# A change to a kernel

A Trainium2 kernel in Tile for eight cores. Each change is traced through the code before it is run; then its result is given, and at the end why.

## The inputs

From the reference program:

~~~python
D_MODEL = 1024
BATCH = 1
SEQ = 2048
DEPTH = 1
DEC_BATCH = 1
DEC_SEQ = 2048
PAST_LEN = 128
HEAD_DIM = 64
N_HEADS = 8
N_KV_HEADS = 2
Q_PER_KV = N_HEADS // N_KV_HEADS
ATTN_WIDTH = N_HEADS * HEAD_DIM
KV_WIDTH = N_KV_HEADS * HEAD_DIM
N_FGROUPS = 8
FGROUP_DIM = 64
F_WIDTH = N_FGROUPS * FGROUP_DIM
MIX_WIDTH = ATTN_WIDTH + F_WIDTH
IN_WIDTH = ATTN_WIDTH + 2 * KV_WIDTH + ATTN_WIDTH + F_WIDTH + F_WIDTH
PLE_DIM = 256
GRID_W = 64
Q_BLOCK = 128
ROPE_THETA = 10000.0
EPS = 1e-6
kernel_name = "hybrid_gqa_fnet_encoder"
_drawn_inputs = setup_float32
def setup_float32(seed: int = 0) -> dict:
    key = jax.random.key(0)
    ks = jax.random.split(key, 16)
    f32 = jnp.float32
    nrm = lambda k, shape, s: jax.random.normal(k, shape, f32) * s
    return {
        "x_prompt": nrm(ks[0], (BATCH, SEQ, D_MODEL), 1.0),
        "x_sample": nrm(ks[1], (DEC_BATCH, DEC_SEQ, D_MODEL), 1.0),
        "p_prompt": nrm(ks[2], (DEPTH, BATCH, SEQ, PLE_DIM), 1.0),
        "p_sample": nrm(ks[3], (DEPTH, DEC_BATCH, DEC_SEQ, PLE_DIM), 1.0),
        "g_norm": 1.0 + nrm(ks[4], (DEPTH, D_MODEL), 0.02),
        "w_in": nrm(ks[5], (DEPTH, D_MODEL, IN_WIDTH), D_MODEL ** -0.5),
        "g_q": 1.0 + nrm(ks[6], (DEPTH, HEAD_DIM), 0.02),
        "g_k": 1.0 + nrm(ks[7], (DEPTH, HEAD_DIM), 0.02),
        "w_fmix": nrm(ks[8], (DEPTH, N_FGROUPS, FGROUP_DIM, FGROUP_DIM), FGROUP_DIM ** -0.5),
        "w_out": nrm(ks[9], (DEPTH, MIX_WIDTH, D_MODEL), MIX_WIDTH ** -0.5),
        "g_ple": 1.0 + nrm(ks[10], (DEPTH, D_MODEL), 0.02),
        "w_ple_gate": nrm(ks[11], (DEPTH, D_MODEL, D_MODEL), D_MODEL ** -0.5),
        "w_ple": nrm(ks[12], (DEPTH, PLE_DIM, D_MODEL), PLE_DIM ** -0.5),
        "g_final": 1.0 + nrm(ks[13], (D_MODEL,), 0.02),
    }
def setup_float32(seed=0):
    import zlib
    import numpy as np
    out = dict(_drawn_inputs(seed))
    spreads = {}
    factors = {'g_norm': 7.738,
     'g_q': 8.0,
     'g_k': 8.0,
     'g_ple': 64.0,
     'g_final': 7.503,
     'p_prompt': 2.987,
     'p_sample': 2.979,
     'w_ple_gate': 4.461,
     'w_ple': 2.982}
    for name, (base, spread) in spreads.items():
        noise = np.random.default_rng([zlib.crc32(name.encode()), seed]).standard_normal(out[name].shape)
        drawn = base * np.exp(spread * noise) if base else spread * noise
        out[name] = __import__('jax').numpy.asarray(drawn.astype(out[name].dtype))
    for name, factor in factors.items():
        out[name] = (out[name] * factor).astype(out[name].dtype)
    return out
def setup_inputs():
    return {k: jnp.asarray(v).astype(jnp.bfloat16) for k, v in setup_float32(0).items()}
~~~

## The kernel

This version passes the check below.

~~~python
import numpy as np
import concourse.bass as bass
import concourse.tile as tile
from concourse import mybir
from concourse.libnrt import (
    TRN2_NUM_CORES_PER_NODE,
    PhysicalAddress,
    get_dma_mask_from_physical,
    logical_to_physical_core_id,
)
F16 = mybir.dt.float16
F32 = mybir.dt.float32
BF16 = mybir.dt.bfloat16
ALU = mybir.AluOpType
ACTF = mybir.ActivationFunctionType
AX = mybir.AxisListType
GROUP = [list(range(8))]
N, D, EPS = 2048, 1024, 1e-6
def input_shard_spec():
    return {}
def _tables():
    rows = N // 64
    inv = 10000.0 ** (-np.arange(16, dtype=np.float64) / 16)
    row = np.repeat(np.arange(rows), 64)[:, None] * inv[None]
    col = np.tile(np.arange(64), rows)[:, None] * inv[None]
    ang = np.concatenate([row, row, col, col], -1)
    cos, sin = np.cos(ang), np.sin(ang)
    sgn = np.where((np.arange(64) // 16) % 2 == 0, -1.0, 1.0)
    sin = sin * sgn
    rope = np.zeros((8, 128, 2, 2, 64), np.float16)
    i = np.arange(128)
    for j in range(8):
        for ab, tok in enumerate((128 * j + i, 1920 - 128 * j + i)):
            rope[j, :, ab, 0] = cos[tok]
            rope[j, :, ab, 1] = sin[tok]
    cs = np.zeros((8, 128, 8, 2, 129), np.float16)
    cx = np.zeros((8, 8, 2, 129), np.float16)
    sc = 1.0 / np.sqrt(N)
    for j in range(8):
        k = 128 * j + np.arange(129)
        for r in range(8):
            n = 128 * r + i
            th = 2 * np.pi * ((n[:, None] * k[None]) % N) / N
            cs[j, :, r, 0] = np.cos(th) * sc
            cs[j, :, r, 1] = np.sin(th) * sc
            th = 2 * np.pi * (((1920 - 128 * r) * k) % N) / N
            cx[j, r, 0] = np.cos(th) * sc
            cx[j, r, 1] = np.sin(th) * sc
    ch = np.zeros((64, 3, 4, 128), np.float16)
    nq = np.zeros((64, 8, 8), np.float16)
    cp = np.arange(64)
    for s in range(4):
        for c in range(32):
            a = 2 * np.pi * ((c * cp) % 64) / 64
            ch[:, 0, s, 32 * s + c] = np.cos(a) / 16
            ch[:, 1, s, 32 * s + c] = np.sin(a) / 16
            ch[:, 2, s, 32 * s + c] = -np.sin(a) / 16
    for g in range(8):
        nq[:, g, g] = np.where(cp % 2 == 0, 1.0, -1.0) / 16
    return rope, cs, cx, ch, nq, np.eye(128, dtype=np.float16)
def _senders():
    node = TRN2_NUM_CORES_PER_NODE
    plans = []
    for parity in (0, 1):
        phys = [logical_to_physical_core_id(lg, parity, trn_type="TRN2") for lg in range(node)]
        plans.append({ps: (lg % 8, phys[lg - lg % 8], get_dma_mask_from_physical(ps, phys[lg - lg % 8])) for lg, ps in enumerate(phys)})
    return plans
def kernel(tc, ins, outs):
    nc = tc.nc
    rope_d, cs_d, cx_d, ch_d, nq_d, id_d = [nc.inline_tensor(t, name=f"tbl{i}") for i, t in enumerate(_tables())]
    xs = [ins["x_prompt"], ins["x_sample"]]
    ps = [ins["p_prompt"], ins["p_sample"]]
    w_in = ins["w_in"][0].rearrange("(a p) c -> p a c", p=128)
    j = nc.sync.partition_id()
    offs = [j * 128, j * (-128) + 1920]
    from contextlib import ExitStack
    es = ExitStack()
    with es:
        P = es.enter_context(tc.tile_pool(name="persist", bufs=1))
        DR = es.enter_context(tc.tile_pool(name="dr", bufs=1, space=bass.MemoryType.DRAM))
        PS = es.enter_context(tc.tile_pool(name="ps", bufs=1, space=bass.MemoryType.PSUM))
        WK = es.enter_context(tc.tile_pool(name="wk", bufs=2))
        st = ExitStack()
        S1 = st.enter_context(tc.tile_pool(name="s1", bufs=1))
        W1 = st.enter_context(tc.tile_pool(name="w1", bufs=2))
        def misc(shape, dt=F32):
            return PS.tile(shape, dt, tag="m", bufs=1, name="m")
        def big(shape, dt=F32):
            return PS.tile(shape, dt, tag="S", bufs=3, name="S")
        us = S1.tile([128, 4, 1024], F16, name="us")
        ue = S1.tile([128, 8, 2, 128], F16, name="ue")
        uo = S1.tile([128, 8, 2, 128], F16, name="uo")
        wf = S1.tile([128, 8, 512], BF16, name="wf")
        wkv = S1.tile([128, 8, 256], BF16, name="wkv")
        wfc = S1.tile([128, 8, 520], F16, name="wfc")
        wq = S1.tile([128, 8, 512], BF16, name="wq")
        uT = S1.tile([128, 8, 512], F16, name="uT")
        wga = S1.tile([128, 8, 512], BF16, name="wga")
        wgf = S1.tile([128, 8, 512], BF16, name="wgf")
        ident = P.tile([128, 128], F16, name="ident")
        nc.scalar.dma_start(out=ident[:], in_=id_d[:, :])
        gn = P.tile([128, 8], BF16, name="gn")
        nc.scalar.dma_start(out=gn[:], in_=ins["g_norm"][0].rearrange("(a p) -> p a", p=128))
        xr = P.tile([128, 4, 1024], BF16, name="xr")
        for s in range(2):
            for ab in range(2):
                nc.sync.dma_start(out=xr[:, s * 2 + ab], in_=xs[s][0, bass.ds(offs[ab], 128), :])
        nc.sync.dma_start(out=wkv[:], in_=w_in[:, :, 512:768])
        rope = S1.tile([128, 2, 2, 64], F16, name="rope")
        nc.sync.dma_start(out=rope[:], in_=rope_d[bass.ds(j, 1)].rearrange("o p a b c -> (o p) a b c"))
        gqk = P.tile([128, 2, 64], BF16, name="gqk")
        nc.scalar.dma_start(out=gqk[:, 0], in_=ins["g_q"][0].partition_broadcast(128))
        nc.scalar.dma_start(out=gqk[:, 1], in_=ins["g_k"][0].partition_broadcast(128))
        nc.sync.dma_start(out=wf[:], in_=w_in[:, :, 1280:1792])
        nc.sync.dma_start(out=wq[:], in_=w_in[:, :, 0:512])
        pT = P.tile([128, 2, 512], BF16, name="pT")
        for s in range(2):
            for ab in range(2):
                b = s * 2 + ab
                nc.sync.dma_start_transpose(out=pT[:, :, b * 128:(b + 1) * 128], in_=ps[s][0, 0, bass.ds(offs[ab], 128), :])
        nc.sync.dma_start(out=wga[:], in_=w_in[:, :, 768:1280])
        gple = P.tile([128, 8], BF16, name="gple")
        wfm = P.tile([64, 8, 64], BF16, name="wfm")
        cht = P.tile([64, 3, 4, 128], F16, name="cht")
        nqt = P.tile([64, 8, 8], F16, name="nqt")
        cst = P.tile([128, 8, 2, 129], F16, name="cst")
        cxt = P.tile([8, 2, 129], F16, name="cxt")
        mhalf = P.tile([128, 16], F32, name="mhalf")
        nc.gpsimd.memset(mhalf[:], -0.5)
        mone = P.tile([128, 16], F32, name="mone")
        nc.gpsimd.memset(mone[:], -1.0)
        kvs = S1.tile([128, 1032], F16, name="kvs")
        kva = P.tile([128, 8, 1032], F16, name="kva")
        gs = S1.tile([128, 2, 520], F16, name="gs")
        gall = P.tile([128, 8, 1040], F16, name="gall")
        vview = kvs[:, 512:1032].rearrange("p (b k c) -> p b k c", b=4, k=2)
        nc.gpsimd.memset(vview[:, :, :, 64:65], 2.0)
        wv = wf[:].rearrange("p a (g c) -> p a g c", g=8)
        cosv = wfc[:, :, 0:256].rearrange("p a (g c) -> p a g c", g=8)
        sinv = wfc[:, :, 264:520].rearrange("p a (g c) -> p a g c", g=8)
        nc.gpsimd.memset(sinv[:, :, :, 0:1], 0.0)
        ones = S1.tile([128, 512], BF16, name="ones")
        nc.vector.memset(ones[:], 0.0)
        gn32 = P.tile([128, 8], F32, name="gn32")
        nc.vector.tensor_copy(out=gn32[:], in_=gn[:])
        qz = P.tile([128, 8, 512], F16, name="qz")
        region = tc.manual_schedule(engines={mybir.EngineType.PE, mybir.EngineType.DVE, mybir.EngineType.Activation, mybir.EngineType.Pool})
        region.__enter__()
        wup = misc([128, 512])
        for _ in range(14):
            nc.tensor.matmul(wup[:], lhsT=ones[:, 0:128], rhs=ones[:], start=True, stop=True)
        ssx = P.tile([128, 4], F32, name="ssx")
        m4 = P.tile([128, 4], F32, name="m4")
        r4 = P.tile([128, 4], F32, name="r4")
        jx = S1.tile([128, 2, 1024], BF16, name="jx")
        def square(b, eng):
            if eng is nc.scalar:
                nc.scalar.activation(out=jx[:, 0], in_=xr[:, b], func=ACTF.Square, accum_out=ssx[:, b:b + 1])
            else:
                nc.vector.scalar_tensor_tensor(out=jx[:, 1], in0=xr[:, b], scalar=1.0, in1=xr[:, b], op0=ALU.mult, op1=ALU.mult, accum_out=ssx[:, b:b + 1])
        def rnorm(s):
            c = slice(2 * s, 2 * s + 2)
            nc.vector.tensor_scalar(out=m4[:, c], in0=ssx[:, c], scalar1=1.0 / D, scalar2=EPS, op0=ALU.mult, op1=ALU.add)
            nc.gpsimd.tensor_tensor(out=r4[:, c], in0=m4[:, c], in1=mhalf[:, 0:2], op=ALU.pow)
        def scale(s):
            for b in (2 * s, 2 * s + 1):
                nc.vector.tensor_scalar(out=us[:, b], in0=xr[:, b], scalar1=r4[:, b:b + 1], scalar2=None, op0=ALU.mult)
        pxs = {}
        def trans(s):
            px = big([128, 8, 2, 128], F16)
            for ab in range(2):
                for a in range(8):
                    nc.tensor.transpose(px[:, a, ab], us[:, 2 * s + ab, a * 128:(a + 1) * 128], ident[:])
            pxs[s] = px
        def evac(s):
            px = pxs[s]
            for a in range(8):
                o, i = uT[:, a, s * 256:(s + 1) * 256], px[:, a].rearrange("p b t -> p (b t)")
                if a >= 4:
                    nc.scalar.activation(out=o, in_=i, func=ACTF.Copy, scale=gn32[:, a:a + 1])
                else:
                    nc.vector.tensor_scalar(out=o, in0=i, scalar1=gn32[:, a:a + 1], scalar2=None, op0=ALU.mult)
        tab = S1.tile([128, 2, 2, 2, 64], F16, name="tab")
        v = lambda a: a.rearrange("p (k h c) -> p k h c", k=2, h=2)
        def tabs(t):
            for ab in range(2):
                nc.vector.tensor_tensor(out=tab[:, t, ab, 0], in0=rope[:, ab, 0], in1=gqk[:, t], op=ALU.mult)
                nc.vector.tensor_tensor(out=v(tab[:, t, ab, 1]), in0=v(rope[:, ab, 1]), in1=v(gqk[:, t])[:, :, ::-1], op=ALU.mult)
        pks = {}
        def kvmm(s):
            pk = big([128, 2, 256])
            for ab in range(2):
                for a in range(8):
                    nc.tensor.matmul(pk[:, ab], lhsT=uT[:, a, s * 256 + ab * 128:s * 256 + ab * 128 + 128], rhs=wkv[:, a], start=a == 0, stop=a == 7)
            pks[s] = pk
        rot = lambda a: a.rearrange("p n (k h c) -> p n k h c", k=2, h=2)[:, :, :, ::-1]
        kst = {}
        def knorm(s):
            pkk = pks[s][:, :, 0:128]
            sq = W1.tile([128, 4, 64], F32, tag="ksq", name="ksq")
            nc.scalar.activation(out=sq[:].rearrange("p (b h) c -> p b (h c)", b=2), in_=pkk, func=ACTF.Square)
            nc.scalar.copy(out=vview[:, 2 * s:2 * s + 2, :, 0:64], in_=pks[s][:, :, 128:256].rearrange("p b (h c) -> p b h c", h=2))
            kr = W1.tile([128, 4, 64], F16, tag="kr", name="kr")
            nc.vector.tensor_copy(out=kr[:].rearrange("p (b h) c -> p b (h c)", b=2), in_=pkk)
            ss = W1.tile([128, 4], F32, tag="kss", name="kss")
            nc.vector.tensor_reduce(out=ss[:], in_=sq[:], axis=AX.X, op=ALU.add)
            nc.vector.tensor_scalar(out=ss[:], in0=ss[:], scalar1=1.0 / 64, scalar2=EPS, op0=ALU.mult, op1=ALU.add)
            rs = W1.tile([128, 4], F32, tag="krs", name="krs")
            nc.gpsimd.tensor_tensor(out=rs[:], in0=ss[:], in1=mhalf[:, 0:4], op=ALU.pow)
            kt1 = W1.tile([128, 4, 64], F16, tag="kt1", name="kt1")
            kt2 = W1.tile([128, 4, 64], F16, tag="kt2", name="kt2")
            for ab in range(2):
                bs = slice(ab * 2, ab * 2 + 2)
                nc.vector.tensor_tensor(out=kt1[:, bs], in0=kr[:, bs], in1=tab[:, 1, ab, 0].unsqueeze(1).to_broadcast([128, 2, 64]), op=ALU.mult)
                nc.vector.tensor_tensor(out=rot(kt2[:, bs])[:, :, :, ::-1], in0=rot(kr[:, bs]), in1=v(tab[:, 1, ab, 1]).unsqueeze(1).to_broadcast([128, 2, 2, 2, 16]), op=ALU.mult)
            nc.vector.tensor_tensor(out=kt1[:], in0=kt1[:], in1=kt2[:], op=ALU.add)
            kst[s] = kt1, rs
        def kfin(s):
            kt1, rs = kst[s]
            kn = W1.tile([128, 4, 64], F16, tag="kn", name="kn")
            nc.vector.tensor_tensor(out=kn[:], in0=kt1[:], in1=rs[:].unsqueeze(2).to_broadcast([128, 4, 64]), op=ALU.mult)
            pt = misc([128, 2, 128], F16)
            for b in range(2):
                nc.tensor.transpose(pt[:, b], kn[:, b * 2:b * 2 + 2].rearrange("p h c -> p (h c)"), ident[:])
            nc.vector.tensor_copy(out=kvs[:, s * 256:s * 256 + 256].rearrange("p (b t) -> p b t", b=2), in_=pt[:])
        def fold_w(aa, e):
            for a in aa:
                e.tensor_tensor(out=cosv[:, a, :, 1:32], in0=wv[:, a, :, 1:32], in1=wv[:, a, :, 63:32:-1], op=ALU.add)
                e.tensor_tensor(out=sinv[:, a, :, 1:32], in0=wv[:, a, :, 1:32], in1=wv[:, a, :, 63:32:-1], op=ALU.subtract)
        def fold_u(s):
            A = uT[:, :, s * 256:s * 256 + 128]
            B = uT[:, :, s * 256 + 128:s * 256 + 256]
            nc.vector.tensor_tensor(out=ue[:, :, s, 1:128], in0=A[:, :, 1:128], in1=B[:, :, 127:0:-1], op=ALU.add)
            nc.vector.tensor_tensor(out=uo[:, :, s, 1:128], in0=A[:, :, 1:128], in1=B[:, :, 127:0:-1], op=ALU.subtract)
            nc.vector.tensor_copy(out=ue[:, :, s, 0:1], in_=A[:, :, 0:1])
            nc.vector.tensor_copy(out=uo[:, :, s, 0:1], in_=A[:, :, 0:1])
        def gmm(s):
            pg = big([128, 2, 512])
            for t, (u_, lo, n_) in enumerate(((ue, 0, 264), (uo, 264, 256))):
                for a in range(8):
                    nc.tensor.matmul(pg[:, t, 0:n_], lhsT=u_[:, a, s], rhs=wfc[:, a, lo:lo + n_], start=a == 0, stop=a == 7)
                nc.scalar.copy(out=gs[:, s, lo:lo + n_], in_=pg[:, t, 0:n_])
        gx = S1.tile([2, 520], F16, name="gx")
        def gxmm():
            px = big([2, 2, 512])
            for t, (lo, n_) in enumerate(((0, 264), (264, 256))):
                for a in range(8):
                    nc.tensor.matmul(px[:, t, 0:n_], lhsT=uT[:, a, 128::256], rhs=wfc[:, a, lo:lo + n_], start=a == 0, stop=a == 7)
                c = nc.scalar.copy(out=gx[:, lo:lo + n_], in_=px[:, t, 0:n_])
            return c
        def q(b, pq):
            for a in range(8):
                nc.tensor.matmul(pq[:], lhsT=uT[:, a, b * 128:(b + 1) * 128], rhs=wq[:, a], start=a == 0, stop=a == 7)
                if a % 2:
                    yield 526
            qr = W1.tile([128, 8, 64], F16, tag="qr", name="qr")
            qsq = W1.tile([128, 8, 64], F32, tag="qsq", bufs=1, name="qsq")
            nc.scalar.activation(out=qsq[:], in_=pq[:].rearrange("p (h c) -> p h c", h=8), func=ACTF.Square)
            nc.scalar.copy(out=qr[:], in_=pq[:].rearrange("p (h c) -> p h c", h=8))
            qss = W1.tile([128, 8], F32, tag="qss", name="qss")
            nc.vector.tensor_reduce(out=qss[:], in_=qsq[:], axis=AX.X, op=ALU.add)
            nc.vector.tensor_scalar(out=qss[:], in0=qss[:], scalar1=64 * EPS, scalar2=None, op0=ALU.add)
            qrs = W1.tile([128, 8], F32, tag="qrs", name="qrs")
            nc.gpsimd.tensor_tensor(out=qrs[:], in0=qss[:], in1=mhalf[:, 0:8], op=ALU.pow)
            qt1 = W1.tile([128, 8, 64], F16, tag="qt1", name="qt1")
            qt2 = W1.tile([128, 8, 64], F16, tag="qt2", name="qt2")
            nc.vector.tensor_tensor(out=qt1[:], in0=qr[:], in1=tab[:, 0, b % 2, 0].unsqueeze(1).to_broadcast([128, 8, 64]), op=ALU.mult)
            nc.vector.tensor_tensor(out=rot(qt2[:])[:, :, :, ::-1], in0=rot(qr[:]), in1=v(tab[:, 0, b % 2, 1]).unsqueeze(1).to_broadcast([128, 8, 2, 2, 16]), op=ALU.mult)
            nc.vector.tensor_tensor(out=qt1[:], in0=qt1[:], in1=qt2[:], op=ALU.add)
            yield 1400
            qn = W1.tile([128, 4, 2, 64], F16, tag="qn", name="qn")
            for kv in range(2):
                nc.vector.tensor_tensor(out=qn[:, :, kv], in0=qt1[:, kv * 4:kv * 4 + 4], in1=qrs[:, kv * 4:kv * 4 + 4].unsqueeze(2).to_broadcast([128, 4, 64]), op=ALU.mult)
            pt = misc([128, 4, 128], F16)
            for p in range(4):
                nc.tensor.transpose(pt[:, p], qn[:, p].rearrange("p h c -> p (h c)"), ident[:])
            for kv in range(2):
                nc.vector.tensor_copy(out=qz[kv * 64:kv * 64 + 64, kv * 4:kv * 4 + 4, b * 128:(b + 1) * 128], in_=pt[kv * 64:kv * 64 + 64])
            yield 280
        def run(gen):
            for _ in gen:
                pass
        square(0, nc.scalar)
        square(1, nc.vector)
        rnorm(0)
        square(2, nc.scalar)
        square(3, nc.vector)
        scale(0)
        trans(0)
        rnorm(1)
        tabs(1)
        scale(1)
        evac(0)
        trans(1)
        kvmm(0)
        nc.gpsimd.memset(qz[64:128, 0:4], 0.0)
        evac(1)
        kvmm(1)
        knorm(0)
        fold_u(0)
        kfin(0)
        knorm(1)
        fold_w((0, 1), nc.vector)
        fold_w((4, 5, 6), nc.gpsimd)
        kfin(1)
        fold_w((2, 3, 7), nc.vector)
        nc.vector.tensor_copy(out=cosv[:, :, :, 0], in_=wv[:, :, :, 0])
        nc.vector.tensor_copy(out=wfc[:, :, 256:264], in_=wv[:, :, :, 32])
        fold_u(1)
        nc.gpsimd.memset(qz[0:64, 4:8], 0.0)
        gxd = DR.tile([8, 2, 520], F16, name="gxd")
        with tc.collective(replica_groups=GROUP, shared_outs=[kva[:], gall[:], gxd[:]], sems=3) as cc:
            i0 = cc.remote_dma_broadcast_einops(kva[:], kvs[:], remote_sem=cc.sems[0], repeat="R p f -> S p R f")
            gmm(0)
            gmm(1)
            lastc = gxmm()
            tabs(0)
            i1 = cc.remote_dma_broadcast_einops(gall[:], gs[:].rearrange("p s c -> p (s c)"), remote_sem=cc.sems[1], repeat="R p f -> S p R f")
            i2 = cc.remote_dma_broadcast_einops(gxd[:], gx[:], remote_sem=cc.sems[2], repeat="R p f -> S R p f")
            with tc.issue_after(lastc.ins):
                nc.scalar.dma_start(out=wgf[:], in_=w_in[:, :, 1792:2304])
                nc.scalar.dma_start(out=wfm[:], in_=ins["w_fmix"][0].rearrange("g c d -> c g d"))
                nc.scalar.dma_start(out=cht[:], in_=ch_d[:, :, :, :])
                nc.scalar.dma_start(out=nqt[:], in_=nq_d[:, :, :])
                nc.scalar.dma_start(out=gple[:], in_=ins["g_ple"][0].rearrange("(a p) -> p a", p=128))
            cc.wait_inc(cc.sems[0], i0, acquire=[kva[:]])
            cc.wait_inc(cc.sems[1], i1, acquire=[gall[:]])
            cc.wait_inc(cc.sems[2], i2, acquire=[gxd[:]])
        gxa = P.tile([8, 2, 520], F16, name="gxa")
        nc.sync.dma_start(out=gxa[:], in_=gxd[:])
        nc.sync.dma_start(out=cst[:], in_=cs_d[bass.ds(j, 1)].rearrange("o p r t k -> (o p) r t k"))
        nc.sync.dma_start(out=cxt[:], in_=cx_d[bass.ds(j, 1)].rearrange("o r t k -> (o r) t k"))
        qs = []
        for b in range(4):
            g_ = q(b, big([128, 512]))
            for _ in range(5):
                next(g_)
            qs.append(g_)
            if b:
                run(qs[b - 1])
        run(qs[3])
        gas = P.tile([128, 4, 512], F16, name="gas")
        gfs = P.tile([128, 4, 512], F16, name="gfs")
        def silu2(pp, dst):
            th = WK.tile([128, 512], F16, tag="th", name="th")
            nc.scalar.activation(out=th[:], in_=pp[:], func=ACTF.Tanh, scale=0.5)
            nc.vector.scalar_tensor_tensor(out=dst, in0=th[:], scalar=1.0, in1=pp[:], op0=ALU.add, op1=ALU.mult)
        def ga(b):
            pp = misc([128, 512])
            for a in range(8):
                nc.tensor.matmul(pp[:], lhsT=uT[:, a, b * 128:(b + 1) * 128], rhs=wga[:, a], start=a == 0, stop=a == 7)
                if a % 2:
                    yield 526
            silu2(pp, gas[:, b])
        def gf(g):
            pp = misc([128, 512])
            for a in range(8):
                nc.tensor.matmul(pp[:], lhsT=wgf[:, a, g * 128:(g + 1) * 128], rhs=uT[:, a], start=a == 0, stop=a == 7)
                if a % 2:
                    yield 526
            silu2(pp, gfs[:, g])
        wc = P.tile([128, 3, 4, 128], F16, name="wc")
        wn = P.tile([8, 4, 128], F16, name="wn")
        mixT = P.tile([128, 8, 512], F16, name="mixT")
        def fprep():
            for t in range(3):
                pw = misc([128, 8, 64])
                for g in range(8):
                    nc.tensor.matmul(pw[:, g], lhsT=cht[:, t, g % 4], rhs=wfm[:, g], start=True, stop=True)
                nc.scalar.copy(out=wc[:, t], in_=pw[:].rearrange("p (a g) c -> p a (g c)", a=4))
                yield 300
            pw = misc([8, 8, 64])
            for g in range(8):
                nc.tensor.matmul(pw[:, g], lhsT=nqt[:, g], rhs=wfm[:, g], start=True, stop=True)
            nc.scalar.copy(out=wn[:], in_=pw[:].rearrange("p (a g) c -> p a (g c)", a=4))
            yield 300
        def dft(s):
            ut = WK.tile([128, 5, 129], F16, tag="ut", name="ut")
            for m, (lo, n_, cs_) in enumerate(((0, 128, 0), (128, 128, 0), (256, 8, 0), (264, 128, 1), (392, 128, 1))):
                pu = misc([128, 129])
                for r in range(8):
                    nc.tensor.matmul(pu[0:n_], lhsT=gall[:, r, s * 520 + lo:s * 520 + lo + n_], rhs=cst[:, r, cs_], start=r == 0, stop=False)
                nc.tensor.matmul(pu[0:n_], lhsT=gxa[:, s, lo:lo + n_], rhs=cxt[:, cs_], start=False, stop=True)
                nc.scalar.copy(out=ut[0:n_, m], in_=pu[0:n_])
                yield 620
            for g in range(4):
                pm = misc([128, 256])
                for ab in range(2):
                    kk = slice(0, 128) if ab == 0 else slice(128, 0, -1)
                    o = pm[:, ab * 128:(ab + 1) * 128]
                    nc.tensor.matmul(o, lhsT=wc[:, 0, g], rhs=ut[:, g // 2, kk], start=True, stop=False)
                    nc.tensor.matmul(o, lhsT=wc[:, 2 - ab, g], rhs=ut[:, 3 + g // 2, kk], start=False, stop=False)
                    nc.tensor.matmul(o, lhsT=wn[:, g], rhs=ut[0:8, 2, kk], start=False, stop=True)
                nc.vector.tensor_tensor(out=mixT[:, 4 + g, s * 256:(s + 1) * 256], in0=pm[:], in1=gfs[:, g, s * 256:(s + 1) * 256], op=ALU.mult)
                yield 420
        negm = P.tile([128, 4, 8, 2], F32, name="negm")
        heads = [0, 4, 1, 5, 2, 6, 3, 7]
        groups = [heads[0:2], heads[2:3], heads[3:5], heads[5:6], heads[6:8]]
        ats = {}
        def combine(b, gi, O):
            grp = groups[gi]
            nh = len(grp)
            i0 = heads.index(grp[0])
            at = ats[b]
            Ob = WK.tile([128, nh, 2, 65], F32, tag=f"Ob{nh}", name="Ob")
            nc.scalar.copy(out=Ob[:], in_=O)
            w = WK.tile([128, nh, 4], F32, tag=f"w{nh}", name="w")
            nc.scalar.activation(out=w[:, :, 1], in_=wd[:, b, i0:i0 + nh], func=ACTF.Exp)
            nc.gpsimd.tensor_tensor(out=Ob[:, :, 0], in0=Ob[:, :, 0], in1=w[:, :, 1:2].to_broadcast([128, nh, 65]), op=ALU.mult)
            nc.gpsimd.tensor_tensor(out=Ob[:, :, 0], in0=Ob[:, :, 0], in1=Ob[:, :, 1], op=ALU.add)
            nc.gpsimd.tensor_tensor(out=w[:, :, 2], in0=Ob[:, :, 0, 64], in1=mone[:, 0:nh], op=ALU.pow)
            nc.gpsimd.tensor_tensor(out=Ob[:, :, 1, 0:64], in0=Ob[:, :, 0, 0:64], in1=w[:, :, 2:3].to_broadcast([128, nh, 64]), op=ALU.mult)
            for hi, h in enumerate(grp):
                nc.gpsimd.tensor_tensor(out=at[:, h * 64:(h + 1) * 64], in0=Ob[:, hi, 1, 0:64], in1=gas[:, b, h * 64:(h + 1) * 64], op=ALU.mult)
        def mixt(b):
            pt = misc([128, 4, 128], F16)
            for i in range(4):
                nc.tensor.transpose(pt[:, i], ats[b][:, i * 128:(i + 1) * 128], ident[:])
            nc.vector.tensor_copy(out=mixT[:, 0:4, b * 128:(b + 1) * 128], in_=pt[:])
            yield 280
        wd = P.tile([128, 4, 8], F32, name="wd")
        Oall = PS.tile([128, 3, 2, 65], F32, tag="O", bufs=1, name="O")
        units = [(b, gi, hi, h, hf) for b in range(4) for gi, grp in enumerate(groups) for hi, h in enumerate(grp) for hf in range(2)]
        Os = {}
        prts = {}
        pend = []
        LAG = 5
        F2 = {}
        def qk(u):
            b, gi, hi, h, hf = units[u]
            s = b // 2
            i = heads.index(h)
            S = big([128, 1024])
            for c in range(2):
                r0 = hf * 4 + c * 2
                nc.tensor.matmul(S[:, c * 512:(c + 1) * 512].rearrange("p (r t) -> p r t", r=2), lhsT=qz[:, h, b * 128:(b + 1) * 128], rhs=kva[:, r0:r0 + 2, s * 256:(s + 1) * 256], start=True, stop=True)
            nm = negm[:, b, i, hf:hf + 1]
            nc.vector.tensor_reduce(out=nm, in_=S[:], axis=AX.X, op=ALU.max, negate=True)
            if hf == 1:
                nc.vector.tensor_tensor(out=nm, in0=nm, in1=negm[:, b, i, 0:1], op=ALU.min)
                nc.gpsimd.tensor_tensor(out=wd[:, b, i:i + 1], in0=nm, in1=negm[:, b, i, 0:1], op=ALU.subtract)
            pr = WK.tile([128, 1024], F16, tag="pr", bufs=4, name="pr")
            nc.scalar.activation(out=pr[:], in_=S[:], func=ACTF.Exp, bias=nm, scale=1.0)
            prT = WK.tile([128, 8, 128], F16, tag="prT", bufs=5, name="prT")
            nc.sync.dma_start_transpose(out=prT[:], in_=pr[:])
            prts[u] = prT
        def pv(u):
            b, gi, hi, h, hf = units[u]
            s, kv = b // 2, h // 4
            nh = len(groups[gi])
            if hi == 0 and hf == 0:
                if gi == 0:
                    ats[b] = WK.tile([128, 512], F16, tag="at", name="at")
                Os[b, gi] = Oall[:, 0:2] if nh == 2 else Oall[:, 2:3]
            O = Os[b, gi]
            prT = prts.pop(u)
            for t in range(8):
                r, t2 = hf * 4 + t // 2, t % 2
                v0 = 512 + (s * 2 + t2) * 130 + kv * 65
                nc.tensor.matmul(O[:, hi, hf], lhsT=prT[:, t], rhs=kva[:, r, v0:v0 + 65], start=t == 0, stop=t == 7)
            if hi == nh - 1 and hf == 1:
                combine(b, gi, O)
                if gi == len(groups) - 1:
                    pend.append((u + LAG + 4, mixt(b)))
        def load2():
            st.close()
            S2 = es.enter_context(tc.tile_pool(name="s2", bufs=1, reuse_waits="tile"))
            F2["W"] = es.enter_context(tc.tile_pool(name="w2", bufs=2, reuse_waits="tile"))
            wo = F2["wo"] = S2.tile([128, 8, 1024], BF16, name="wo")
            nc.sync.dma_start(out=wo[:], in_=ins["w_out"][0].rearrange("(a p) c -> p a c", p=128))
            wg = F2["wg"] = S2.tile([128, 8, 1024], BF16, name="wg")
            nc.sync.dma_start(out=wg[:], in_=ins["w_ple_gate"][0].rearrange("(a p) c -> p a c", p=128))
            wple = F2["wple"] = S2.tile([128, 2, 1024], BF16, name="wple")
            nc.sync.dma_start(out=wple[:], in_=ins["w_ple"][0].rearrange("(a p) c -> p a c", p=128))
            gfin = F2["gfin"] = S2.tile([128, 1024], BF16, name="gfin")
            nc.sync.dma_start(out=gfin[:], in_=ins["g_final"][:].partition_broadcast(128))
            F2["pl"] = S2.tile([128, 4, 1024], F16, name="pl")
            F2["yb"] = S2.tile([128, 4, 1024], BF16, name="yb")
            return
            yield
        halves = [slice(0, 512), slice(512, 1024)]
        def ple(b):
            for hs in halves:
                pp = misc([128, 512])
                for a in range(2):
                    nc.tensor.matmul(pp[:], lhsT=pT[:, a, b * 128:(b + 1) * 128], rhs=F2["wple"][:, a, hs], start=a == 0, stop=a == 1)
                nc.scalar.activation(out=F2["pl"][:, b, hs], in_=pp[:], func=ACTF.Copy, scale=0.5)
                yield 526
        def rstd(ss, c, tag):
            v_ = F2["W"].tile([128, 1], F32, tag=tag + "v", name="rv")
            nc.gpsimd.tensor_scalar(out=v_[:], in0=ss[:], scalar1=c * 4096.0 / D, scalar2=c * EPS, op0=ALU.mult, op1=ALU.add)
            r_ = F2["W"].tile([128, 1], F32, tag=tag + "r", name="rr")
            nc.gpsimd.tensor_tensor(out=r_[:], in0=v_[:], in1=mhalf[:, 0:1], op=ALU.pow)
            return r_
        hts, r1s = {}, {}
        def half_psum(late):
            if late:
                ph = big([128, 1024])
                return [ph[:, hs] for hs in halves]
            return [None, None]
        def outp(b, late):
            W2, wo = F2["W"], F2["wo"]
            tk = slice(b * 128, (b + 1) * 128)
            h = W2.tile([128, 1024], F16, tag="h", bufs=3, name="h")
            ss = W2.tile([128, 1], F32, tag="hss", name="hss")
            phs = half_psum(late)
            for i, hs in enumerate(halves):
                o = phs[i] if late else misc([128, 512])[:]
                for n_, a in enumerate((4, 5, 6, 7, 0, 1, 2, 3)):
                    nc.tensor.matmul(o, lhsT=mixT[:, a, tk], rhs=wo[:, a, hs], start=a == 4, stop=a == 3)
                    if n_ % 2:
                        yield 526
                nc.vector.tensor_tensor(out=h[:, hs], in0=o, in1=xr[:, b, hs], op=ALU.add)
            jk = W2.tile([128, 1024], BF16, tag="jk", bufs=1, name="jk")
            nc.scalar.activation(out=jk[:], in_=h[:], func=ACTF.Square, scale=1.0 / 64, accum_out=ss[:])
            r1s[b] = rstd(ss, 4.0, "a")
            hts[b] = h
        def gate(b, late):
            W2, wg, pl, yb = F2["W"], F2["wg"], F2["pl"], F2["yb"]
            h = hts[b]
            hT = W2.tile([128, 8, 128], F16, tag="hT", name="hT")
            for i4 in range(2):
                pt = misc([128, 4, 128], F16)
                for i in range(4):
                    nc.tensor.transpose(pt[:, i], h[:, (i4 * 4 + i) * 128:(i4 * 4 + i + 1) * 128], ident[:])
                nc.vector.tensor_tensor(out=hT[:, i4 * 4:i4 * 4 + 4], in0=pt[:], in1=gple[:, i4 * 4:i4 * 4 + 4].unsqueeze(2).to_broadcast([128, 4, 128]), op=ALU.mult)
                yield 500
            y = W2.tile([128, 1024], F16, tag="y", name="y")
            th = W2.tile([128, 1024], F16, tag="gt", name="gt")
            phs = half_psum(late)
            for q_, hs in enumerate(halves):
                o = phs[q_] if late else misc([128, 512])[:]
                for a in range(8):
                    nc.tensor.matmul(o, lhsT=hT[:, a], rhs=wg[:, a, hs], start=a == 0, stop=a == 7)
                    if a % 2:
                        yield 526
                nc.scalar.activation(out=th[:, hs], in_=o, func=ACTF.Tanh, scale=r1s[b][:])
                nc.vector.scalar_tensor_tensor(out=y[:, hs], in0=th[:, hs], scalar=1.0, in1=pl[:, b, hs], op0=ALU.add, op1=ALU.mult)
                nc.vector.tensor_tensor(out=y[:, hs], in0=y[:, hs], in1=h[:, hs], op=ALU.add)
            jk = W2.tile([128, 1024], BF16, tag="jk", bufs=1, name="jk")
            ss2 = W2.tile([128, 1], F32, tag="yss", name="yss")
            nc.scalar.activation(out=jk[:], in_=y[:], func=ACTF.Square, scale=1.0 / 64, accum_out=ss2[:])
            r2 = rstd(ss2, 1.0, "b")
            nc.vector.scalar_tensor_tensor(out=yb[:, b], in0=y[:], scalar=r2[:], in1=F2["gfin"][:], op0=ALU.mult, op1=ALU.mult)
        queue = [q(2, big([128, 512]))] if False else []
        queue += [q(b, None) for b in ()]
        queue += [ga(b) for b in range(4)] + [gf(g) for g in range(4)] + [load2(), fprep(), dft(0), dft(1)] + [ple(b) for b in range(4)]
        credit, cur = 4000, None
        for u in range(64 + LAG):
            if u < 64:
                qk(u)
            if u >= LAG:
                pv(u - LAG)
            if u:
                credit = min(credit, 2000) + 480
            while credit > 0:
                if cur is None:
                    due = [p for p in pend if p[0] <= u]
                    if due:
                        pend.remove(due[0])
                        cur = due[0][1]
                    elif queue:
                        cur = queue.pop(0)
                        if isinstance(cur, tuple):
                            cur = q(cur[1], misc([128, 512]))
                    else:
                        break
                c = next(cur, None)
                if c is None:
                    cur = None
                else:
                    credit -= c
        for g_ in ([cur] if cur else []) + queue + [p[1] for p in pend]:
            run(g_)
        outs_order = [outp(0, True), outp(1, True), gate(0, True), outp(2, True), gate(1, True), outp(3, True), gate(2, True), gate(3, True)]
        for g_ in outs_order:
            run(g_)
        region.__exit__(None, None, None)
        yb = F2["yb"]
        recv = DR.tile([4, 8, 128, 1024], BF16, name="recv")
        plans = _senders()
        node = TRN2_NUM_CORES_PER_NODE
        alike = plans[0] == plans[1]
        jj = nc.sync.partition_id()
        with tc.collective(replica_groups=GROUP, shared_outs=[recv[:]], sems=4) as cc:
            for b in range(4):
                for arm in tc.SwitchCoreId([mybir.EngineType.Pool], n=node if alike else 4 * node):
                    pl_ = plans[arm.node_id_4 & 1]
                    rank, dst, mask = pl_[arm.pa.phys]
                    if rank == 0:
                        total = sum(bin(m_).count("1") for r_, d_, m_ in pl_.values() if d_ == arm.pa.phys and r_ != 0)
                        if b == 0:
                            cc.wait_entry_barrier(synchronizes=[recv[:]])
                        cc.wait_inc(cc.sems[b], total, acquire=[recv[b]])
                    else:
                        pa = PhysicalAddress.from_phys(dst)
                        cc.remote_dma(recv[b, rank], yb[:, b], remote_sem=cc.sems[b], pid=pa.pnc, routing_id=pa.rid, dma_engine_mask=mask)
                s, ab = b // 2, b % 2
                r0 = 0 if ab == 0 else 1920
                nc.scalar.dma_start(out=outs[s][0, r0:r0 + 128, :], in_=yb[:, b])
                with tc.If(jj == 0):
                    for r in range(1, 8):
                        r0 = 128 * r if ab == 0 else 1920 - 128 * r
                        nc.sync.dma_start(out=outs[s][0, r0:r0 + 128, :], in_=recv[b, r])
~~~

## The check

Each version is built for the chip and then run in the instruction-level simulator with its race detector on. The run must end, and the outputs must be finite and agree with the reference within bounds. A version can fail by a data race, a semaphore race, a deadlock, NaN or inf, wrong values, a read of memory that it has not written, or a refusal by the build. The simulator fills memory that was never written with NaN and refuses most reads of bytes that still belong to an earlier tile. Tile gives a tile its slot at its first write; tiles of one tag take their slots in the order in which the code first writes them, while other ready work may be reordered; a deadlock over slots is found when the kernel is built.

## Change 1, to the kernel above

~~~diff
--- before.py
+++ after.py
@@ -195,13 +195,15 @@
             pks[s] = pk
         rot = lambda a: a.rearrange("p n (k h c) -> p n k h c", k=2, h=2)[:, :, :, ::-1]
         kst = {}
+        def kcopy(s):
+            kr = W1.tile([128, 4, 64], F16, tag="kr", name="kr")
+            nc.scalar.copy(out=kr[:].rearrange("p (b h) c -> p b (h c)", b=2), in_=pks[s][:, :, 0:128])
+            nc.scalar.copy(out=vview[:, 2 * s:2 * s + 2, :, 0:64], in_=pks[s][:, :, 128:256].rearrange("p b (h c) -> p b h c", h=2))
+            kst[s] = kr
         def knorm(s):
-            pkk = pks[s][:, :, 0:128]
-            sq = W1.tile([128, 4, 64], F32, tag="ksq", name="ksq")
-            nc.scalar.activation(out=sq[:].rearrange("p (b h) c -> p b (h c)", b=2), in_=pkk, func=ACTF.Square)
-            nc.scalar.copy(out=vview[:, 2 * s:2 * s + 2, :, 0:64], in_=pks[s][:, :, 128:256].rearrange("p b (h c) -> p b h c", h=2))
-            kr = W1.tile([128, 4, 64], F16, tag="kr", name="kr")
-            nc.vector.tensor_copy(out=kr[:].rearrange("p (b h) c -> p b (h c)", b=2), in_=pkk)
+            kr = kst[s]
+            sq = W1.tile([128, 4, 64], BF16, tag="ksq", name="ksq")
+            nc.vector.tensor_tensor(out=sq[:], in0=kr[:], in1=kr[:], op=ALU.mult)
             ss = W1.tile([128, 4], F32, tag="kss", name="kss")
             nc.vector.tensor_reduce(out=ss[:], in_=sq[:], axis=AX.X, op=ALU.add)
             nc.vector.tensor_scalar(out=ss[:], in0=ss[:], scalar1=1.0 / 64, scalar2=EPS, op0=ALU.mult, op1=ALU.add)
@@ -253,6 +255,7 @@
                 nc.tensor.matmul(pq[:], lhsT=uT[:, a, b * 128:(b + 1) * 128], rhs=wq[:, a], start=a == 0, stop=a == 7)
                 if a % 2:
                     yield 526
+            yield 0
             qr = W1.tile([128, 8, 64], F16, tag="qr", name="qr")
             qsq = W1.tile([128, 8, 64], F32, tag="qsq", bufs=1, name="qsq")
             nc.scalar.activation(out=qsq[:], in_=pq[:].rearrange("p (h c) -> p h c", h=8), func=ACTF.Square)
@@ -293,30 +296,38 @@
         evac(0)
         trans(1)
         kvmm(0)
-        nc.gpsimd.memset(qz[64:128, 0:4], 0.0)
+        tabs(0)
         evac(1)
         kvmm(1)
+        kcopy(0)
+        kcopy(1)
+        fold_w((4, 5), nc.gpsimd)
+        fold_w((0, 1, 2), nc.vector)
         knorm(0)
-        fold_u(0)
+        fold_w((3,), nc.vector)
+        knorm(1)
+        q0 = q(0, big([128, 512]))
+        for _ in range(5):
+            next(q0)
         kfin(0)
-        knorm(1)
-        fold_w((0, 1), nc.vector)
-        fold_w((4, 5, 6), nc.gpsimd)
         kfin(1)
-        fold_w((2, 3, 7), nc.vector)
+        fold_w((6,), nc.gpsimd)
         nc.vector.tensor_copy(out=cosv[:, :, :, 0], in_=wv[:, :, :, 0])
         nc.vector.tensor_copy(out=wfc[:, :, 256:264], in_=wv[:, :, :, 32])
+        fold_w((7,), nc.vector)
+        fold_u(0)
         fold_u(1)
-        nc.gpsimd.memset(qz[0:64, 4:8], 0.0)
         gxd = DR.tile([8, 2, 520], F16, name="gxd")
         with tc.collective(replica_groups=GROUP, shared_outs=[kva[:], gall[:], gxd[:]], sems=3) as cc:
             i0 = cc.remote_dma_broadcast_einops(kva[:], kvs[:], remote_sem=cc.sems[0], repeat="R p f -> S p R f")
             gmm(0)
             gmm(1)
+            i1 = cc.remote_dma_broadcast_einops(gall[:], gs[:].rearrange("p s c -> p (s c)"), remote_sem=cc.sems[1], repeat="R p f -> S p R f")
             lastc = gxmm()
-            tabs(0)
-            i1 = cc.remote_dma_broadcast_einops(gall[:], gs[:].rearrange("p s c -> p (s c)"), remote_sem=cc.sems[1], repeat="R p f -> S p R f")
             i2 = cc.remote_dma_broadcast_einops(gxd[:], gx[:], remote_sem=cc.sems[2], repeat="R p f -> S R p f")
+            nc.gpsimd.memset(qz[64:128, 0:4], 0.0)
+            nc.gpsimd.memset(qz[0:64, 4:8], 0.0)
+            run(q0)
             with tc.issue_after(lastc.ins):
                 nc.scalar.dma_start(out=wgf[:], in_=w_in[:, :, 1792:2304])
                 nc.scalar.dma_start(out=wfm[:], in_=ins["w_fmix"][0].rearrange("g c d -> c g d"))
@@ -330,15 +341,6 @@
         nc.sync.dma_start(out=gxa[:], in_=gxd[:])
         nc.sync.dma_start(out=cst[:], in_=cs_d[bass.ds(j, 1)].rearrange("o p r t k -> (o p) r t k"))
         nc.sync.dma_start(out=cxt[:], in_=cx_d[bass.ds(j, 1)].rearrange("o r t k -> (o r) t k"))
-        qs = []
-        for b in range(4):
-            g_ = q(b, big([128, 512]))
-            for _ in range(5):
-                next(g_)
-            qs.append(g_)
-            if b:
-                run(qs[b - 1])
-        run(qs[3])
         gas = P.tile([128, 4, 512], F16, name="gas")
         gfs = P.tile([128, 4, 512], F16, name="gfs")
         def silu2(pp, dst):
@@ -426,6 +428,7 @@
         pend = []
         LAG = 5
         F2 = {}
+        Ss = {}
         def qk(u):
             b, gi, hi, h, hf = units[u]
             s = b // 2
@@ -439,6 +442,9 @@
             if hf == 1:
                 nc.vector.tensor_tensor(out=nm, in0=nm, in1=negm[:, b, i, 0:1], op=ALU.min)
                 nc.gpsimd.tensor_tensor(out=wd[:, b, i:i + 1], in0=nm, in1=negm[:, b, i, 0:1], op=ALU.subtract)
+            Ss[u] = S, nm
+        def ex(u):
+            S, nm = Ss.pop(u)
             pr = WK.tile([128, 1024], F16, tag="pr", bufs=4, name="pr")
             nc.scalar.activation(out=pr[:], in_=S[:], func=ACTF.Exp, bias=nm, scale=1.0)
             prT = WK.tile([128, 8, 128], F16, tag="prT", bufs=5, name="prT")
@@ -544,15 +550,16 @@
             nc.vector.scalar_tensor_tensor(out=yb[:, b], in0=y[:], scalar=r2[:], in1=F2["gfin"][:], op0=ALU.mult, op1=ALU.mult)
         queue = [q(2, big([128, 512]))] if False else []
         queue += [q(b, None) for b in ()]
-        queue += [ga(b) for b in range(4)] + [gf(g) for g in range(4)] + [load2(), fprep(), dft(0), dft(1)] + [ple(b) for b in range(4)]
+        queue += [("q", 1), ga(0), ("q", 2), ("q", 3)] + [ga(b) for b in range(1, 4)] + [gf(g) for g in range(4)] + [load2(), fprep(), dft(0), dft(1)] + [ple(b) for b in range(4)]
         credit, cur = 4000, None
         for u in range(64 + LAG):
             if u < 64:
                 qk(u)
+            if 1 <= u <= 64:
+                ex(u - 1)
             if u >= LAG:
                 pv(u - LAG)
-            if u:
-                credit = min(credit, 2000) + 480
+            credit = min(credit, 4000 if u < 4 else 1200) + 480
             while credit > 0:
                 if cur is None:
                     due = [p for p in pend if p[0] <= u]
@@ -568,6 +575,8 @@
                 c = next(cur, None)
                 if c is None:
                     cur = None
+                    if u >= 4:
+                        break
                 else:
                     credit -= c
         for g_ in ([cur] if cur else []) + queue + [p[1] for p in pend]:
~~~

### Trace

1. Hunks in order.
- `kcopy(s)` is new. ACT copies pk to `kr` (tag "kr", 2 bufs) and to `vview`. `knorm` takes `kr` from `kst[s]`, and squares it on DVE into a BF16 `sq`.
- `q` gains `yield 0` after its matmuls.
- Prologue: `tabs(0)` moves up, `kcopy` and `fold_w` are re-split, `q0` matmuls are issued before `kfin`, `fold_u(0)` moves later, and the `qz` memsets move into the collective.
- Collective: `i1` now precedes `gxmm()`, and `run(q0)` follows the memsets.
- The `qs` loop for b = 0..3 is gone.
- `qk` is split into `qk` and `ex`; `ex(u - 1)` runs in trip u.
- Queue: `("q", 1), ga(0), ("q", 2), ("q", 3)`, then `ga(1..3)`, `gf`, and the rest. The credit rule changes, and a `break` is added after a finished generator when `u >= 4`.

2. `kst[s]` holds `kr` after `kcopy`, then `knorm` overwrites it with `kt1, rs`, which `kfin` unpacks. The order kcopy(0), kcopy(1), knorm(0), knorm(1), kfin(0), kfin(1) gives each reader its writer. Two `kr`, two `kt1` and two `krs` are live against two bufs each, so the tags are exactly sufficient.

3. Is BF16 `sq` a precision fault? `ss` stays F32 and the reduction is into F32. Each square is rounded by at most about 2^-9 and 64 are summed, so `rs` moves by roughly 1e-4 relative. With logits in the low hundreds that shifts a score by a few hundredths. The inputs are bf16 already; this is small.

4. Does `fold_w` still cover every a? (4,5), (0,1,2), (3), (6), (7) make 0..7. Column 0 of `sinv` is still memset, and `cosv[..., 0]` and `wfc[:, :, 256:264]` are copied before `gmm`. Complete.

5. `qz` memsets write partitions 64:128 of heads 0:4 and 0:64 of heads 4:8. `q` writes 0:64 of heads 0:4 and 64:128 of heads 4:8, which are disjoint areas. `run(q0)` writes b = 0 before `qk(0)`.

6. PSUM tag "S", three slots of two banks: px0, px1, pk0, pk1, q0, gmm0, gmm1, gxmm. The question is whether gxmm waits on q0's slot, whose ACT reads come after the `gx` copy on ACT. Slots come from a free pool, and gmm0's last reader, its `nc.scalar.copy`, precedes gxmm on ACT. A slot other than q0's is therefore free to be taken, and the printed lines force no cycle. A strictly rotating allocation would close one; nothing printed says that it rotates.

7. `ex`: in trip u, S of u and of u-1 are live, two of three slots. prT of units u-5 to u-1 makes five, matching `bufs=5`, since `pv(u - 5)` is issued in the same trip. The last `ex` is unit 63 at u = 64, and `pv(63)` follows at u = 68. Nothing overflows.

8. Queue with `misc` at one buf: `cur = q(cur[1], misc([128, 512]))` holds the bank through the matmuls. The ACT reads `qsq` and `qr` come before `pt = misc(...)`, and only one generator runs at a time. That bank is handed on in order.

9. The removed `qs` loop had put all of `qz` ahead of the main loop, and the old queue began with `ga(0)..ga(3)`. So the credits must now finish q(b) before u = 16b and ga(b) before `combine(b, 0)`. Costs: q yields 4×526, 0, 1400, 280; ga yields 4×526 and only then, on a fifth `next`, issues `silu2(pp, gas[:, b])`.
- u=0: 4480. q(1) takes 3784, leaving 696; ga(0) takes two yields, -356.
- u=1: 124 to -402. u=2: 78 to -448 (fourth yield).
- u=3: 32; `next` ends ga(0), writing `gas[:, 0]`; q(2) starts, -494.

q(1) is done at u = 0, before `qk(16)`. `combine(0, 0)` comes with pv(3) at u = 8, after the write at u = 3.

10. Middle trips.
- u=4: -14. u=5: 466 to -60. u=6: 420 to -106. u=7: 374 to -152. u=8: 328, yield 0, then 1400: -1072.
- u=9: -592. u=10: -112. u=11: 368, 280 leaves 88, q(2) ends, `break`.
- u=12: 568; q(3): 42, -484. u=13: -4. u=14: 476 to -50. u=15: 430 to -96. u=16: 384 to -1016.
- u=17: -536. u=18: -56. u=19: 424 to 144, q(3) ends, `break`.

q(2) is needed at u = 32 and q(3) at u = 48; both are early.

11. Now ga(1).
- u=20: 624; 98, then -428 (two yields).
- u=21: 52 to -474. u=22: 6 to -520 (fourth yield). u=23: -40.
- u=24: 440; the fifth `next` issues `silu2` into `gas[:, 1]`.

Which trip reads it? b = 1 has units 16 to 31. Group 0 is heads 0 and 4, units 16 to 19, so `combine(1, 0, O)` fires in pv(19), at u = 24. Inside a trip the order is `qk`, `ex`, `pv(u - LAG)`, and only then `while credit > 0`. So `in1=gas[:, b, h * 64:(h + 1) * 64]` with b = 1, h = 0 and 4 is traced before the `silu2` that writes `gas[:, 1]`.

12. Could another line have filled `gas[:, 1]`? The only writer is `silu2(pp, gas[:, b])` in `ga(b)`. `gas` is a "persist" tile without a memset. Dependencies follow program order, so the read is no RAW on the later write; that write is ordered after the read as WAR. The Pool multiply takes bytes that nothing in `gas` has written, on every schedule. `at` then goes through `mixt(1)` to the output.

13. Remaining: mixt(0), due at 24, runs at u = 25 (920 to 640). ga(2) takes u = 26 and 27 and ends at u = 29, ahead of pv(35) at u = 40. Only group 0 of b = 1 is short, as group 1 fires with pv(21) at u = 26.

14. Weighing: the read at u = 24 is fixed by the trace order and independent of timing, since the credits are Python constants. The slot question of step 6 is only a possibility. The forecast is a read of never-written `gas[:, 1]` in `combine(1, 0)`; the NaN that the simulator put there would be its later symptom.

Verdict before the run: it reads memory that it has not written, or goes out of bounds (chance of passing: 4 in 100).

### Result

The version read memory that it had not written, or went out of bounds.

~~~text
concourse.bass_interp.WorkerFailure: Worker process crashed during simulation: 1 (exit code 1), 2 (exit code 1), 3 (exit code 1), 4 (exit code 1), 5 (exit code 1), 6 (exit code 1), 7 (exit code 1), 8 (exit code 1)
Worker 1 raised RuntimeError: Attempt to read data for sbuf tensor gas_477 (id: 65) accessed memory that's uninitialized
(The other workers' errors are in this exception's `raised`, and on stderr.)
~~~

## Trying a fix

Steps 9 to 12 found this fault. The message's `gas_477` is the `gas` tile, read uninitialized: step 11's `combine(1, 0)` at u = 24 precedes `silu2`. A repair can end ga(1) earlier; q(3), needed only at u = 48, can yield its place.

~~~diff
--- before.py
+++ after.py
@@ -551,5 +551,5 @@
         queue = [q(2, big([128, 512]))] if False else []
         queue += [q(b, None) for b in ()]
-        queue += [("q", 1), ga(0), ("q", 2), ("q", 3)] + [ga(b) for b in range(1, 4)] + [gf(g) for g in range(4)] + [load2(), fprep(), dft(0), dft(1)] + [ple(b) for b in range(4)]
+        queue += [("q", 1), ga(0), ("q", 2), ga(1), ("q", 3), ga(2), ga(3)] + [gf(g) for g in range(4)] + [load2(), fprep(), dft(0), dft(1)] + [ple(b) for b in range(4)]
         credit, cur = 4000, None
         for u in range(64 + LAG):
~~~

ga(1) starts at u = 12 and its fifth `next` writes `gas[:, 1]` at u = 16, eight trips before the read. q(3) runs from u = 17 to 24, well before u = 48; ga(2) ends at u = 29 and ga(3) at u = 33, before u = 40 and 56. `misc` still has one user at a time. What remains is a fault hidden past u = 24, such as the BF16 `sq` in `knorm` costing too much accuracy. Chance of passing: 87 in 100.

The patched version passed the check.

The pass agrees with the new order: by the printed credits `gas[:, 1]` is issued at u = 16, with the reader left in its trip. It also clears the BF16 `sq` against the check's bounds; the patched version was not run on a chip. The patch cures the fault and keeps every hunk; q(3) alone is put back, from u = 19 to u = 24. Placing `ga(1)` right behind `ga(0)` would mend it too, with the write at u = 8.

## Why change 1 failed

Tile takes dependencies from program order, so a write traced after a read cannot feed it; inside a trip the printed loop traces `pv` before the `while`. Before the change the queue began with `ga(0)` to `ga(3)` and credit 4000, which issued `gas[:, 1]` at u = 1. A chip would be harmed: it would multiply stale SBUF bytes into `at` for heads 0 and 4 of b = 1 (not run).

The trace in hindsight. The forecast was right.

Steps 9 to 12 decided it and hold when recounted. Step 13 also recounts: only group 0 of b = 1 is short.

Step 6 left the PSUM slot rotation as a guess. The simulator reached the `gas` read, so the build had found no slot deadlock. Step 3 gives too small a bound: BF16 keeps eight significant bits, so rounding a square errs by up to about 2^-8, not 2^-9; its estimate of about 1e-4 for `rs` stays the right order. Step 3's BF16 `sq` was not settled by the failing run, which ended before the outputs were compared; the patched version keeps it and passes.

To carry over. When a change reorders a generator queue or its credit budget, hand-run the credits and compare the trip in which each producer issues its last write with the trip in which the first consumer is traced, including the order inside that trip.
